# A change to a kernel

A Trainium2 kernel in raw Bass. Each change is traced through the code before it is run; then its result is given, and at the end why.

## The inputs

From the reference program:

~~~python
D_MODEL = 1024
BATCH = 1
SEQ = 256
DEPTH = 1
DEC_BATCH = 8
DEC_SEQ = 1
PAST_LEN = 2048
PAGE_SIZE = 128
N_META = 16
H_A = 4
DK_A = 128
DV_A = 128
D_A_K = H_A * DK_A
D_A_V = H_A * DV_A
H_B = 4
DK_B = 128
DV_B = 128
D_B_K = H_B * DK_B
D_B_V = H_B * DV_B
CONV_W = 4
D_CONV = 2 * D_B_K + D_B_V
CHUNK = 64
D_IN = 2 * D_A_K + 2 * D_A_V + D_CONV + 2 * H_B + D_B_V + 2 * D_MODEL
N_EXPERTS = 32
TOP_K = 4
D_FF = D_MODEL
SWIGLU_LIMIT = 7.0
SWIGLU_ALPHA = 1.702
MOE_BLOCK = 128
RMS_EPS = 1e-6
L2_EPS = 1e-6
kernel_name = "hgrn2_gdn_parallel_moe_step"
~~~

The reference program's inputs, by name, type and shape:

~~~text
x_prompt: float32 [1, 256, 1024]
x_sample: float32 [8, 1, 1024]
state_hgrn: float32 [1, 8, 4, 128, 128]
state_gdn: float32 [1, 8, 4, 128, 128]
state_conv: float32 [1, 8, 3, 1536]
meta_tokens: float32 [16, 1024]
lb_param: float32 [2, 512]
norm_mix: float32 [1, 1024]
w_in: float32 [1, 1024, 6152]
conv_w: float32 [1, 4, 1536]
a_log: float32 [1, 4]
dt_bias: float32 [1, 4]
hgrn_norm_w: float32 [1, 128]
gdn_norm_w: float32 [1, 128]
w_oa: float32 [1, 512, 1024]
w_ob: float32 [1, 512, 1024]
w_out: float32 [1, 1024, 1024]
norm_ffn: float32 [1, 1024]
w_router: float32 [1, 1024, 32]
b_router: float32 [1, 32]
w_gu: float32 [1, 32, 1024, 2048]
b_gu: float32 [1, 32, 2048]
w_down: float32 [1, 32, 1024, 1024]
b_down: float32 [1, 32, 1024]
norm_final: float32 [1024]
~~~

## The kernel

This version passes the check below. Parts that the changes do not touch are left out, as marked.

~~~python
import concourse.bass as bass
from concourse import mybir
from contextlib import ExitStack
F32 = mybir.dt.float32
BF16 = mybir.dt.bfloat16
I32 = mybir.dt.int32
U32 = mybir.dt.uint32
ALU = mybir.AluOpType
ACT = mybir.ActivationFunctionType
AX = mybir.AxisListType
RMS_EPS = 1e-6
L2_EPS = 1e-6
# ... lines 13 to 15 left out
def hybrid_decoder_step(nc, x_prompt, x_sample, state_hgrn, state_gdn, state_conv, meta_tokens, lb_param,
# ... lines 17 to 20 left out
    _, SEQ, D = x_prompt.shape
    NS = x_sample.shape[0]
    NM = meta_tokens.shape[0]
    _, _, H, DK, DV = state_hgrn.shape
# ... lines 25 to 34 left out
    TQ = T - SA
    TP = 96
    NI = T // TP
    C = 32
# ... lines 39 to 44 left out
    NBX = NE + (TQ * TOP_K) // CAP
# ... lines 46 to 61 left out
    LAST_BANKS = (5, 0, 3)
# ... lines 63 to 65 left out
    ROWS = (128, 128, NS)
    TILES = (2, 0, 1)
    TOK = (0, 128, 256)
    SMALL = 792
    DOWN0 = 16
    COMB0 = 26
    AHEAD = 4
# ... lines 73 to 75 left out
    with ctx:
# ... lines 77 to 85 left out
        x_tok = sb("x_tok", [128, NI, D])
# ... lines 87 to 89 left out
        ident = sb("ident", [128, 128])
# ... lines 91 to 94 left out
        diag = sb("diag", [128, C])
# ... lines 96 to 99 left out
        epsb = sb("epsb", [128, 1])
# ... lines 101 to 108 left out
        def wk(at, n, parts=128):
# ... lines 110 to 126 left out
        xh = wk(0, NI * D).rearrange("p (i d) -> p i d", i=NI)
# ... lines 128 to 133 left out
        b_f32 = projf[0:3 * NE, 0:3 * D]
        hid_g, hid_u, hid_s, hid = (projf[:, 512 * j:512 * j + 512] for j in range(4))
        hidT = projf[:, 2048:2560].rearrange("p (c t) -> p c t", c=4)
        y_out = projf[:, 2560:3072]
        hidT_last = projf[:, 11904:12416].rearrange("p (c t) -> p c t", c=4)
        share_last = projf[:, 13520:13520 + TQ]
# ... lines 140 to 143 left out
        share = projf[:, 13312:13312 + TQ // 2].bitcast(BF16)
        ident_bf = projf[:, 13456:13520].bitcast(BF16)
        y_parts = [a.bitcast(BF16) for a in (projf[:, 12832:13088], featf[:, 512:768], featf[:, 768:1024])]
# ... lines 147 to 150 left out
        sel_gu = projf[0:3 * NE, 12752:12752 + CAP // 2].bitcast(BF16)
        sel_dn = projf[0:3 * NE, 12784:12784 + CAP // 2].bitcast(BF16)
        nfin_b = featf[:, 1024:1024 + D]
        x2h = projf[:, 0:NI * D].rearrange("p (i d) -> p i d", i=NI)
# ... lines 155 to 160 stand in the diff
        held5 = featf[:, 512:2560]
        spA, spB = (wide[:, 2, 512 * j:512 * j + 512].rearrange("p (h v) -> p h v", h=H) for j in range(2))
        cv = [wk(3072 + 1536 * g, HT) for g in range(3)]
        g_tri = wk(0, NI * H * TP, TP).rearrange("p (i h t) -> p i h t", i=NI, h=H)
# ... lines 165 to 172 left out
        at = [0]
# ... lines 174 to 188 left out
        ss, rstd = small(NI), small(NI)
# ... lines 190 to 201 left out
        b3 = rsmall(3 * D // 2, parts=3 * NE).bitcast(BF16)
# ... lines 203 to 230 left out
        ps = ctx.enter_context(nc.psum_tensor("ps", [128, 8, 512], F32))
        psf = ps[:].rearrange("p b n -> p (b n)")
        bank = lambda j: ps[:, j, :]
        pair_dram = dram("pair_dram", [NP, C, C])
        inv_dram = dram("inv_dram", [NP, C, C])
        sg = {name: sem(name) for name in """
# ... lines 237 to 250 left out
            woa_in wob_in wout_in wout2_in wout_lo_used merged_ready oab_done mix_done x2_ready
            x2_summed x2_normed x2_high x2_rest x2_mid x2_low x2_turned xTa_ready xTb_ready lg_done sel_made route_in x2_root bias_in nfin_in
            route_consts top_exp rank_done cnt_done
            hot_built rows_picked rows_taken y_rest y_mid y_split hots_built share_turned
# ... lines 255 to 261 stand in the diff
        for owner, names in (("vector_mark", """
                eps_ready prm_ready lb_diff ab_copied ab_taken buf_taken g_pre g_ready conv_packed a_fg a_diff w_rt_ready G_taken lt_diff a_kdiff stA_diag kA_ready PT_ready MT_ready stA_packed qdec_ready kB_taken vB_taken inv_ready stB_packed stB_delta stB_diag top_diff nb_ready
                """), ("tensor_mark", """
                prm_turned ab_rows_done ab_done buf_turned vA_turned bcast_done conv_turned scA_done scB_done beta_done kA_turned kB_turned vB_turned wT_done stB_kS
# ... lines 266 to 285 left out
            def tell(self, ins, name, n=1):
                own, count = mark[name] if name in mark else (sg[name], n)
                ins.then_inc(own, 1)
                self.eng.wait_ge(own, count)
        block = ctx.enter_context(nc.Block())
        @block.sync
        def _(sp):
            sp.dma_start(x_tok[:, 0, :], x_prompt[0, 0:128, :]).then_inc(sg["x_in0"], 16)
            sp.dma_start(x_tok[:, 1, :], x_prompt[0, 128:256, :]).then_inc(sg["x_in1"], 16)
            sp.dma_start(x_tok[0:NS, 2, :], x_sample[:, 0, :]).then_inc(sg["x_in2"], 16)
            sp.dma_start(x_tok[S0:SA, 2, :], meta_tokens).then_inc(sg["x_in2"], 16)
            sp.dma_start(x_tok[SA:SE, 2, :], x_sample[:, 0, :]).then_inc(sg["x_in2"], 16)
# ... lines 298 to 345 left out
            for p in range(3):
                sp.dma_start(b_f32[NE * p:NE * p + NE, 0:2 * D], b_gu[0]).then_inc(sg["bias_in"], 16)
                sp.dma_start(b_f32[NE * p:NE * p + NE, 2 * D:3 * D], b_down[0]).then_inc(sg["bias_in"], 16)
# ... lines 349 to 353 left out
            sp.dma_start(br_b, b_router.to_broadcast([128, NE])).then_inc(sg["route_in"], 16)
# ... lines 355 to 429 left out
            nb = sp.value_load(nbi[0:1, 0:1], min_val=NE, max_val=NBX)
            for name, before in half_in[:6]:
                sp.sem_inc(sg[name], 16 * (NE - 1) - before)
            with sp.Fori(NE - 1, nb) as b:
# ... lines 434 to 446 left out
            e = expert(nb - 1)
# ... lines 448 to 456 left out
            sp.wait_ge(sg["prompt_stored"], 32)
            sp.wait_ge(sg["f_ready"], 2)
            sp.dma_start(y_prompt[0, 0:128, :], x_tok[:, 0, :]).then_inc(sg["out_stored"], 16)
            sp.wait_ge(sg["f_ready"], 3)
# ... lines 461 to 469 stand in the diff
            gp = nc.gpsimd
            def masked(out, pattern, base, mult, op=ALU.is_ge, fill=0.0):
                L(gp.affine_select(out=out, in_=out, compare_op=op, fill=fill, base=base, pattern=pattern,
                                   channel_multiplier=mult))
            L(gp.memset(ident[:], 0.0))
            masked(ident[:], [[-1, 128]], 0, 1, ALU.not_equal, 1.0)
            gp.sem_inc(sg["consts"], 1)
            L(gp.memset(w_ab[:, :, 2 * H:C], 0.0))
            L(gp.memset(ones[:], 1.0))
            L(gp.memset(tri, 1.0))
            masked(tri, [[C, NCC], [1, C]], 0, -1)
            masked(tri, [[-C, NCC], [0, C]], 0, 1)
            L(gp.memset(diag[:], 0.0))
            L(gp.memset(lead[:], 1.0))
            for m, base in ((causal, 0), (strict, -1)):
                L(gp.memset(m[:], 1.0))
                for h in range(H):
                    masked(m[C * h:C * h + C], [[1, C]], base, -1)
            for h in range(H):
                masked(diag[C * h:C * h + C], [[-1, C]], 0, 1, ALU.not_equal, 1.0)
                masked(lead[C * h:C * h + C], [[0, 1]], -S0, 1)
                masked(lead[C * h:C * h + C], [[0, 1]], SA - 1, -1)
            for g0, g1, n in ((Q_, F_, SA), (F_, G_, S0), (G_, QB_, SA), (QB_, Z_, S0), (Z_, NFT, SA)):
                L(gp.memset(proj[:, g0:g1, 0:n], 0.0))
# ... lines 494 to 499 stand in the diff
                             pattern=[[1, C], [-1, C]], channel_multiplier=0).then_inc(mark["pairX_one"][0], 1)
            pool.wait_ge(sg["stA_in"], 16)
            pool.wait_ge(*mark["a_fg"])
            for b in range(NS):
                L(gp.tensor_tensor(st4[:, b], st4[:, b], smf[:, :, b:b + 1].to_broadcast([128, H, DV]), ALU.mult))
            gp.sem_inc(mark["stA_decayed"][0], 1)
# ... lines 506 to 508 left out
            gp.tensor_tensor(flat4(G_), flat4(G_), flat4(F_), ALU.mult).then_inc(sg["silu_done"], 1)
            pool.wait_ge(sg["n_sig"], 2)
            gp.tensor_tensor(flat4(Z_), flat4(Z_), W1, ALU.mult).then_inc(sg["silu_done"], 1)
            pool.wait_ge(sg["stB_in"], 16)
            pool.wait_ge(sg["G_exps"], 2)
            for b in range(NS):
                L(gp.tensor_tensor(st4[:, b], st4[:, b], sbeg[:, :, b:b + 1].to_broadcast([128, H, DV]), ALU.mult))
            gp.sem_inc(mark["stB_decayed"][0], 1)
# ... lines 517 to 519 left out
            iot = lambda out, pattern, base, mult: L(gp.iota(out, pattern=pattern, base=base, channel_multiplier=mult,
                                                             allow_small_or_imprecise_dtypes=True))
            L(gp.memset(lower, -1.0))
            for q in range(2):
                masked(lower[:, q:q + 1], [[0, 1]], -NE * (q + 1), 1)
            gp.sem_inc(sg["route_consts"], 1)
# ... lines 526 to 531 left out
            L(gp.memset(eh3, 0.0))
            for q in range(3):
                masked(eh3[:, 0:NE], [[-1, NE]], -NE * q, 1, ALU.not_equal, 1.0)
            L(gp.memset(triT, 1.0))
# ... lines 536 to 538 left out
            L(gp.tensor_copy(ident_bf, ident[:]))
            pool.wait_ge(sg["prompt_stored"], 32)
            for a in (rank, gate, lg, selm, m8):
                L(gp.memset(a, 0.0))
            gp.sem_inc(sg["route_consts"], 1)
            L.tell(gp.memset(projf[:, 10368:10880], 0.0), "parts_zero")
            def pick(out, b, name):
                gp.tensor_copy(out, eh3[:, bass.ds(b, 1)].to_broadcast([3 * NE, CAP])).then_inc(sg[name], 1)
# ... lines 547 to 550 left out
            L.tell(gp.tensor_tensor(smp_x2h, smp_x2h, smp_parts[C:C + NS, :], ALU.subtract), "x2_rest", 2)
            pool.wait_ge(sg["x2_high"], 3)
            L.tell(gp.tensor_tensor(x2h[:, 1, :], x2h[:, 1, :], x2_parts[1][:, 0, :], ALU.subtract), "x2_rest", 3)
            pool.wait_ge(sg["x2_mid"], 2)
            L.tell(gp.tensor_tensor(smp_parts[2 * C:2 * C + NS, :], smp_x2h, smp_mid, ALU.subtract), "x2_low", 2)
            pool.wait_ge(sg["x2_mid"], 3)
            L.tell(gp.tensor_tensor(x2_parts[1][:, 2, :], x2h[:, 1, :], x2_parts[1][:, 1, :], ALU.subtract), "x2_low", 3)
            pick(sel_dn, 0, "sel_dn_ready")
            gp.sem_inc(sg["sel_dn_ready"], AHEAD)
            pool.wait_ge(sg["gate_clipped"], AHEAD + 1)
            pick(sel_gu, 1, "sel_gu_ready")
            pool.wait_ge(*mark["nb_ready"])
            nb = pool.value_load(nbi[0:1, 0:1], min_val=NE, max_val=NBX)
            with pool.Fori(1, nb) as b:
# ... lines 565 to 567 left out
                pool.wait_ge(sg["gate_clipped"], AHEAD + b + 1)
# ... lines 569 to 571 left out
        def _(pe):
# ... lines 573 to 576 left out
            tr(bank(0)[:, 0:74], prm_rows[0:74, :], ident[0:74, 0:74]).then_inc(mark["prm_turned"][0], 1)
            for i in range(NI):
                r = X_ROWS[i]
                pe.wait_ge(sg["x_normed"], i + 1)
                for k in range(KT):
                    last = tr(bank(2 + 2 * i + k // 4)[:, r * (k % 4):r * (k % 4) + r], xh[0:r, i, 128 * k:128 * k + 128],
                              ident[0:r, 0:r])
# ... lines 584 to 734 left out
            def turnA(j):
# ... lines 736 to 738 left out
                tr(bank(5)[:, 0:128], o_sb, ident[:]).then_inc(sg["oA_turned"], 1)
# ... lines 740 to 783 left out
            def turnB(j):
# ... lines 785 to 789 left out
                tr(bank(6)[:, 0:128], o_sb, ident[:]).then_inc(sg["oB_turned"], 1)
# ... lines 791 to 876 left out
            def turn_samples():
                pe.wait_ge(sg["x2_ready"], 1)
                for k in range(KT):
                    last = tr(bank(2)[:, NS * k:NS * k + NS], x_tok[0:NS, 2, 128 * k:128 * k + 128], ident[0:NS, 0:NS])
                last.then_inc(sg["x2_turned"], 1)
            LOGIT_BANK = (6, 0, 2)
            def logits(p, k0=0, k1=KT):
                i = TILES[p]
                r = ROWS[i]
                if p == 0:
                    pe.wait_ge(*mark["w_rt_ready"])
                for k in range(k0, k1):
# ... lines 889 to 892 left out
                    last = mm(bank(LOGIT_BANK[i])[0:r, 0:NE], xnT[:, k, TOK[i]:TOK[i] + r], w_rt[:, k, :],
# ... lines 894 to 896 left out
            def count_ranks(p):
                pe.wait_ge(sg["sel_made"], p + 1)
                i = TILES[p]
                r = ROWS[i]
                out = bank(7)[0:r, NE * i:NE * i + NE]
                last = mm(out, triT[0:r, 0:r], selm[0:r, i, :], start=True, stop=p == 0)
                for o in range(p):
                    ro = ROWS[TILES[o]]
# ... lines 905 to 946 left out
            for i in range(NI):
                r = ROWS[i]
# ... lines 949 to 965 left out
            def turn_rows(b):
                pe.wait_ge(sg["rows_taken"], b + 1)
                pe.sem_inc(sg["wait_passed"], 1)
                for c in range(4):
                    last = tr(turned[:, c, :], xg[:, 256 * (c // 2) + c % 2:256 * (c // 2) + 256:2], ident[:])
                last.then_inc(sg["xg_turned"], 1)
            def turn_share(b):
                pe.wait_ge(sg["hots_built"], AHEAD + b + 1)
                for i in range(NI):
                    r = ROWS[i]
                    mm(bank(7)[:, TOK[i]:TOK[i] + r], hots[:, i, :], ident_bf[:, 0:r], start=True, stop=True)
# ... lines 977 to 1012 stand in the diff
                for c in range(4):
                    last = tr(hid_T[:, c, :], hid[:, c::4], ident[:])
                last.then_inc(sg["hid_turned"], 1)
            def gate_up(b, count01, spared=False, late=False, turn=False, share_of=None, next_rows=True, add_of=None, held=False):
# ... lines 1017 to 1022 left out
                for k in range(KT):
# ... lines 1024 to 1049 left out
                    if add_of is not None and k >= 5:
                        if k == 5:
                            pe.wait_ge(sg["y_split"], AHEAD + add_of + 1)
                        combine(6 * add_of + COMB0, k - 5)
            def down(b, add_at=(0, 2, 4), turns=False, h=hidT, spared=False, y=4, late=False):
                pe.wait_ge(sg["sel_dn_ready"], AHEAD + b + 1)
                if y == 4:
                    pe.wait_ge(sg["y_ready"], AHEAD + b + 1)
                for j in range(2):
                    mm(bank(y)[64 * j:64 * j + 64, :], sel_dn, b3[:, 2048 + 512 * j:2560 + 512 * j], start=True, stop=False)
                pe.wait_ge(sg["hidT_ready"], AHEAD + b + 1)
                for k in range(KT):
# ... lines 1062 to 1080 left out
                    if k in add_at:
                        if k == add_at[0]:
                            pe.wait_ge(sg["y_split"], AHEAD + b)
                        combine(6 * b + COMB0 - 6, add_at.index(k))
# ... lines 1085 to 1090 left out
            for name in ("share_turned", "hid_turned"):
                pe.sem_inc(sg[name], AHEAD)
            pe.sem_inc(sg["gu_used"], GU0)
            pe.sem_inc(sg["down_used"], DOWN0)
            pe.sem_inc(sg["comb_taken"], COMB0)
            pe.wait_ge(sg["hot_built"], 2)
            pe.wait_ge(sg["x2_normed"], NI)
            for j in range(2):
                last = mm(bank(2)[64 * j:64 * j + 64, :], hot_f32, x2h[:, 1, 512 * j:512 * j + 512], start=False, stop=True)
# ... lines 1100 to 1109 left out
            nb = pe.value_load(nbi[0:1, 0:1], min_val=NE, max_val=NBX)
# ... lines 1111 to 1117 left out
            with pe.Fori(NE - 3, nb - 2) as b:
# ... lines 1119 to 1121 left out
            gate_up(nb - 1, 8 * NE + 16, late=True, turn=True, share_of=nb - 3, next_rows=False, add_of=nb - 3)
            down(nb - 2, (), turns=True, late=True)
            turn_share(nb - 1)
            down(nb - 1, (), h=hidT_last, spared=True, y=2)
            pe.wait_ge(sg["y_split"], AHEAD + nb - 1)
            pe.sem_inc(sg["wait_passed"], 1)
            pe.wait_ge(sg["comb_taken"], 6 * nb + COMB0 - 12)
            pe.sem_inc(sg["wait_passed"], 1)
            combine_under(0)
            pe.wait_ge(sg["share_ready"], AHEAD + nb + 1)
            pe.wait_ge(sg["y_ready"], AHEAD + nb + 1)
            combine_last(0)
            pe.wait_ge(sg["up_clipped"], nb + 1)
            combine_under(1)
# ... lines 1136 to 1141 stand in the diff
            f = nc.scalar.activation
            act.dma_start(prm_rows[0:KT, :], norm_mix.rearrange("l (k p) -> (l k) p", p=128)).then_inc(sg["prm_in"], 16)
            act.dma_start(prm_rows[8:16, :], lb_param.rearrange("r (h p) -> (r h) p", p=128)).then_inc(sg["prm_in"], 16)
            act.dma_start(prm_rows[16:64, :], conv_w.rearrange("l j (f p) -> (l j f) p", p=128)).then_inc(sg["prm_in"], 16)
# ... lines 1146 to 1148 left out
            act.dma_start(alb, a_log.to_broadcast([TP, H])).then_inc(sg["par_in"], 16)
            act.dma_start(dtb, dt_bias.to_broadcast([TP, H])).then_inc(sg["par_in"], 16)
            act.wait_ge(*mark["eps_ready"])
            L(f(smx[:, 0, 0:1], epsb[:, 0:1], ACT.Sqrt))
            for i in range(NI):
                r = X_ROWS[i]
                act.wait_ge(sg[f"x_in{i}"], 16 if i < 2 else 48)
                L(f(xh[0:r, i, :], x_tok[0:r, i, :], ACT.Square, accum_out=ss[0:r, i:i + 1]))
                L.tell(f(rstd[0:r, i:i + 1], ss[0:r, i:i + 1], ACT.Sqrt, scale=1.0 / D, bias=epsb[0:r, 0:1]), "x_summed", i + 1)
            act.wait_ge(*mark["prm_ready"])
            for i in range(NI):
                r, c0 = X_ROWS[i], X_COL[i]
                act.wait_ge(sg["x_turned"], 2 * i + 2)
                for k in range(4, KT):
                    last = f(feat[:, k, c0:c0 + r], bank(3 + 2 * i)[:, r * (k - 4):r * (k - 4) + r], ACT.Copy,
                             scale=prmT[:, k:k + 1])
# ... lines 1165 to 1187 left out
            L.tell(f(Gl, Gl, ACT.Ln, bias=1.0), "g_exp")
# ... lines 1189 to 1202 left out
            L.tell(f(wideh(2), group(F_), ACT.Sigmoid, scale=-1.0), "a_sig", 3)
            take_tiles(20, 24)
            conv_sigmoid(2)
            for g in range(2):
                act.wait_ge(sg["conv_done"], g + 1)
                L.tell(f(cvh(g), group(QB_ + H * g), ACT.Square), "sq_ready", g + 1)
# ... lines 1209 to 1212 left out
            L.tell(f(vtA, by_chunk(psf[:, 0:NCH * DV]), ACT.Copy), "vA_taken", 1)
# ... lines 1214 to 1216 left out
            for g in range(2):
                act.wait_ge(sg["l2_done"], g + 1)
                L.tell(f(cv[g], psf[:, 1536 * (1 - g):1536 * (1 - g) + HT], ACT.Ln, bias=epsb[:, 0:1]), "l2_log", g + 1)
            for g in range(2):
                L.tell(f(cv[g], cv[g], ACT.Exp, scale=-0.5), "l2_root", g + 1)
            act.wait_ge(*mark["a_diff"])
            L.tell(f(wideh(0), group(F_), ACT.Exp), "a_exp", 1)
            L.tell(f(group(F_), group(F_), ACT.Exp, scale=-1.0), "a_exp", 2)
# ... lines 1225 to 1265 left out
            def root_B(j):
                act.wait_ge(sg["oB_done"], j + 1)
                L(f(sq_out, bank(4)[:, 0:DV], ACT.Square, scale=float(DV) ** -0.5, accum_out=ssB[:, j:j + 1]))
                L.tell(f(ssB[:, j:j + 1], ssB[:, j:j + 1], ACT.Sqrt, bias=epsb[:, 0:1]), "oB_root", j + 1)
# ... lines 1270 to 1286 left out
            def square_sum(p):
                i = TILES[p]
                r = ROWS[i]
                act.wait_ge(sg["x2_ready"], 2 * p + 1)
                junk = x2h[:, i, :] if p else smp_junk
                L(f(junk, x_tok[0:r, i, :], ACT.Square, accum_out=ss[0:r, i:i + 1]))
                L.tell(f(rstd[0:r, i:i + 1], ss[0:r, i:i + 1], ACT.Sqrt, scale=1.0 / D, bias=epsb[0:r, 0:1]), "x2_summed", p + 1)
            def take_xT(p):
                i = TILES[p]
                act.wait_ge(sg["x2_turned"], 2 * p if p else 1)
                if p:
                    ins = f(xnT[:, 0:4, TOK[i]:TOK[i] + 128], bank((6, 0)[i]).rearrange("p (k t) -> p k t", k=4), ACT.Copy)
                else:
                    ins = f(xnT[:, :, TOK[i]:TOK[i] + NS], bank(2)[:, 0:KT * NS].rearrange("p (k t) -> p k t", k=KT), ACT.Copy)
                L.tell(ins, "xTa_ready", p + 1)
            def normed(p):
                i = TILES[p]
                r = ROWS[i]
                act.wait_ge(sg["x2_root"], p + 1)
                L.tell(f(x2h[:, i, :] if p else smp_x2h, x_tok[0:r, i, :], ACT.Copy, scale=rstd[0:r, i:i + 1]), "x2_normed", p + 1)
            def high(i, n):
                L.tell(f(x2_parts[i][:, 0, :], x2h[:, i, :], ACT.Copy), "x2_high", n)
            def middle(i, n):
                act.wait_ge(sg["x2_rest"], n)
                L.tell(f(x2_parts[i][:, 1, :], x2h[:, i, :], ACT.Copy), "x2_mid", n)
# ... lines 1312 to 1329 left out
            act.sem_inc(sg["y_ready"], AHEAD + 1)
            act.sem_inc(sg["hidT_ready"], AHEAD)
# ... lines 1332 to 1334 left out
            def sigmoid(b):
                act.wait_ge(sg["gate_clipped"], AHEAD + b + 1)
                f(hid_s, hid_g, ACT.Sigmoid, scale=SWIGLU_ALPHA).then_inc(sg["sig_ready"], 1)
            def take_hidT(b, out=hidT):
                act.wait_ge(sg["hid_turned"], AHEAD + b + 1)
                f(out, bank(3).rearrange("p (c t) -> p c t", c=4), ACT.Copy).then_inc(sg["hidT_ready"], 1)
            def take_y(b, last=False):
                act.wait_ge(sg["down_used"], DOWN0 + 4 * b + 4)
                act.wait_ge(sg["share_ready"], AHEAD + b + 2)
                act.wait_ge(sg["y_split"], AHEAD + b)
                g = gs_last if last else gs
                ins = f(y_out, bank(2 if last else 4), ACT.Copy, scale=g[:, 0:1])
                if not last:
                    ins = f(y_parts[0], bank(2 if last else 4), ACT.Copy, scale=g[:, 0:1])
                ins.then_inc(sg["y_ready"], 1)
                if not last:
                    act.wait_ge(sg["y_rest"], AHEAD + b + 1)
                    f(y_parts[1], y_out, ACT.Copy).then_inc(sg["y_mid"], 1)
# ... lines 1353 to 1361 left out
            sigmoid(0)
            act.wait_ge(sg["gu_used"], GU0 + KT + 5)
            take_hidT(0)
            take_rows(2)
# ... lines 1366 to 1371 stand in the diff
                take_y(b - 1)
                take_hidT(b)
                take_rows(b + 2)
            sigmoid(nb - 2)
            take_y(nb - 3)
            take_hidT(nb - 2)
            sigmoid(nb - 1)
            take_hidT(nb - 1, hidT_last)
# ... lines 1380 to 1395 stand in the diff
            L = Steps(dve, "dve_step")
            v = nc.vector
            tt, ts, stt = v.tensor_tensor, v.tensor_scalar, v.scalar_tensor_tensor
            group = lambda g: proj[:, g:g + H, :]
            flat = lambda g: proj[:, g:g + H, :].rearrange("p h t -> p (h t)")
            last_dim = lambda a: a.rearrange("p i (h o) -> p i h o", o=1)
            L.tell(v.memset(epsb[:], RMS_EPS), "eps_ready")
            dve.wait_ge(*mark["prm_turned"])
            L.tell(v.tensor_copy(prmT, bank(0)[:, 0:74]), "prm_ready")
            for i in range(NI):
                r = X_ROWS[i]
                dve.wait_ge(sg["x_summed"], i + 1)
                L(v.reciprocal(rstd[0:r, i:i + 1], rstd[0:r, i:i + 1]))
                L.tell(ts(xh[0:r, i, :], x_tok[0:r, i, :], rstd[0:r, i:i + 1], None, ALU.mult), "x_normed", i + 1)
            for i in range(NI):
# ... lines 1411 to 1413 left out
                w = prmT[:, 0:4].rearrange("p (k o) -> p k o", o=1).to_broadcast([128, 4, r])
# ... lines 1415 to 1421 left out
            L(tt(smx[:, 0, 0:H], lbt, omlb, ALU.add))
            L(v.reciprocal(smx[:, 0, 0:H], smx[:, 0, 0:H]))
            L(tt(lbt, lbt, smx[:, 0, 0:H], ALU.mult))
            L(ts(omlb, lbt, -1.0, 1.0, ALU.mult, ALU.add))
# ... lines 1426 to 1432 left out
            dtb3 = dtb.rearrange("p (o h) -> p o h", o=1).to_broadcast([TP, NI, H])
            alb3 = alb.rearrange("p (o h) -> p o h", o=1).to_broadcast([TP, NI, H])
            L(tt(Gt, ab[:, :, 0:H], dtb3, ALU.add))
# ... lines 1436 to 1439 left out
            L(tt(gt, gt, Gl, ALU.add))
            L(tt(gt, gt, alb3, ALU.mult))
            L(ts(gt, gt, -1.0, None, ALU.mult))
            L(tt(g_smp, ident[0:TP, SA:SE].rearrange("p (o b) -> p o b", o=1).to_broadcast([TP, H, NS]),
                 gt[:, 0, :].rearrange("p (h o) -> p h o", o=1).to_broadcast([TP, H, NS]), ALU.mult))
            L(v.tensor_reduce(unsampled, ident[0:TP, SA:SE], AX.X, ALU.add))
            L(ts(unsampled, unsampled, -1.0, 1.0, ALU.mult, ALU.add))
            L(ts(gt[:, 0, :], gt[:, 0, :], unsampled, None, ALU.mult))
            L(tt(g_tri, tri.rearrange("p (a b) t -> p a (b t)", a=1).to_broadcast([TP, NI * H, TP])
                 .rearrange("p (i h) t -> p i h t", i=NI), last_dim(gt).to_broadcast([TP, NI, H, TP]), ALU.mult))
# ... lines 1450 to 1456 left out
            cw = lambda j: prmT[:, 16 + FC * j:16 + FC * j + FC].rearrange("p (f o) -> p f o", o=1).to_broadcast([128, FC, NS])
            L(tt(smx, conv_pack[:, :, 0:NS], cw(CW - 1), ALU.mult))
            for j in range(CW - 1):
                L(tt(smy, bufT[:, :, :, j], cw(j), ALU.mult))
                L(tt(smx, smx, smy, ALU.add))
            for g in range(3):
                cvg = cv[g].rearrange("p (h t) -> p h t", h=H)
                L(v.memset(cvg[:, :, 0:S0], 0.0))
                for h in range(H):
# ... lines 1466 to 1468 left out
                    for s in range(1, CW):
                        w = prmT[:, 16 + FC * (CW - 1 - s) + fi:17 + FC * (CW - 1 - s) + fi]
                        L(stt(out=cvg[:, h, S0:T], in0=raw[:, fi, S0 - s:T - s], scalar=w, in1=cvg[:, h, S0:T],
                              op0=ALU.mult, op1=ALU.add))
# ... lines 1473 to 1478 left out
            L(stt(out=flat(Q_), in0=flat(Q_), scalar=SCALE, in1=W0, op0=ALU.mult, op1=ALU.mult))
            for h in range(H):
                L(ts(wideh(1)[:, h, :], wideh(1)[:, h, :], omlb[:, h:h + 1], lbt[:, h:h + 1], ALU.mult, ALU.add))
            L(tt(wideh(2), wideh(2), omlb.rearrange("p (h o) -> p h o", o=1).to_broadcast([128, H, T]), ALU.mult))
# ... lines 1483 to 1487 left out
            for h in range(H):
                L(v.tensor_tensor_scan(wideh(1)[:, h, :], keep[:], proj[:, F_ + h, :], 0.0, ALU.mult, ALU.add))
            chunked = lambda a: a.rearrange("p (n t) -> p n t", t=C)
            NN = HT // C
            L.tell(tt(chunked(flat(F_)), chunked(W1), chunked(W1)[:, :, C // 2 - 1:C // 2].to_broadcast([128, NN, C]),
                      ALU.subtract), "a_diff")
            dve.wait_ge(sg["l2_root"], 1)
            L(stt(out=flat(QB_), in0=flat(QB_), scalar=SCALE, in1=cv[0], op0=ALU.mult, op1=ALU.mult))
# ... lines 1496 to 1560 left out
            def add_outer(r, outer, added):
                dve.wait_ge(sg[outer], r + 1)
                for h in range(H):
                    st = st4[:, 4 * r:4 * r + 4, h, :]
                    tt(st, st, bank(h).rearrange("p (b v) -> p b v", b=4), ALU.add).then_inc(sg[added], 1)
            def update(S, dec, h, n, done):
                if n == 0:
                    v.tensor_copy(S[:, h, :], bank(h)[:, 0:DV]).then_inc(sg[done], 1)
                else:
                    stt(out=S[:, h, :], in0=S[:, h, :], scalar=dec[:, h, n:n + 1], in1=bank(h)[:, 0:DV],
                        op0=ALU.mult, op1=ALU.add).then_inc(sg[done], 1)
# ... lines 1572 to 1709 left out
            def select(p):
# ... lines 1711 to 1713 left out
                L(stt(out=lg[0:r, i, :], in0=bank((6, 0, 2)[i])[0:r, 0:NE], scalar=rstd[0:r, i:i + 1], in1=br_b[0:r],
                      op0=ALU.mult, op1=ALU.add))
# ... lines 1716 to 1718 left out
                L(tt(oneh[0:r], iota_e[0:r].rearrange("p (o e) -> p o e", o=1).to_broadcast([r, TOP_K, NE]),
                     i8f[0:r].rearrange("p (j o) -> p j o", o=1).to_broadcast([r, TOP_K, NE]), ALU.is_equal))
                L.tell(v.tensor_reduce(selm[0:r, i, :], oneh[0:r].rearrange("p j e -> p e j"), AX.X, ALU.add), "sel_made", p + 1)
                L(ts(selb[0:r, i], selm[0:r, i], FAR, -FAR, ALU.mult, ALU.add))
            def rest_of_first():
                dve.wait_ge(sg["x2_high"], 1)
                L.tell(tt(x2h[:, 0, :], x2h[:, 0, :], x2_parts[0][:, 0, :], ALU.subtract), "x2_rest", 1)
            def place(p):
                i = TILES[p]
                r = ROWS[i]
                dve.wait_ge(sg["rank_done"], max(p + 1, 2))
                L(tt(rank[0:r, i, 0:NE], bank(7)[0:r, NE * i:NE * i + NE], selb[0:r, i], ALU.add))
                out = (hot_smp, hot[:, 0, :], hot_f32)[p]
                ins = tt(out, iota_s[0:r, 0:CAP], rank[0:r, i, 0:1].to_broadcast([r, CAP]), ALU.is_equal)
# ... lines 1733 to 1746 left out
            L.tell(tt(x2_parts[0][:, 2, :], x2h[:, 0, :], x2_parts[0][:, 1, :], ALU.subtract), "x2_low", 1)
# ... lines 1748 to 1754 left out
            over_tiles = lambda a: a.rearrange("p (o e) -> p o e", o=1).to_broadcast([128, NI, NE])
            def build_hot(b):
                tt(hot, iota_s[:, 0:CAP].rearrange("p (o s) -> p o s", o=1).to_broadcast([128, NI, CAP]),
                   rank[:, :, bass.ds(b, 1)].to_broadcast([128, NI, CAP]), ALU.is_equal).then_inc(sg["hot_built"], 1)
            def build_hots(b):
                tt(hots, iota_s.rearrange("p (o s) -> p o s", o=1).to_broadcast([128, NI, 128]),
                   rank[:, :, bass.ds(b, 1)].to_broadcast([128, NI, 128]), ALU.is_equal)
# ... lines 1762 to 1764 left out
            for name in ("hots_built", "hid_ready", "gate_clipped", "y_rest", "y_mid", "y_split"):
                dve.sem_inc(sg[name], AHEAD)
            dve.sem_inc(sg["share_ready"], AHEAD + 1)
            dve.sem_inc(sg["comb_done"], 4 * NI)
            dve.sem_inc(sg["up_clipped"], 1)
            L.tell(tt(ge, lg, m8[:, :, 0:1].to_broadcast([128, NI, NE]), ALU.subtract), "top_diff")
# ... lines 1771 to 1774 left out
            w_norm = norm_pair.rearrange("p (d c o) -> p c d o", d=2, o=1).to_broadcast([128, 4, 2, CAP])
# ... lines 1776 to 1783 left out
            L(v.tensor_reduce(gsum, ge, AX.X, ALU.add))
            L(ts(gsum, gsum, 0.5, None, ALU.max))
            L(v.reciprocal(gsum, gsum))
            L(tt(gate[:, :, 0:NE], ge, gsum.rearrange("p (i o) -> p i o", o=1).to_broadcast([128, NI, NE]), ALU.mult))
            def hidden(b, more=True):
# ... lines 1789 to 1791 left out
                dve.wait_ge(sg["gate_clipped"], AHEAD + b + 1)
# ... lines 1793 to 1796 left out
                stt(out=hid_u, in0=hid_u, scalar=1.0, in1=hid_g, op0=ALU.add, op1=ALU.mult).then_inc(sg["gu_mult"], 1)
# ... lines 1798 to 1800 left out
            def take_share(b, out=share, g=gs):
                dve.wait_ge(sg["share_turned"], AHEAD + b + 1)
                v.tensor_copy(out, bank(7)[:, 0:TQ])
                v.tensor_reduce(g, bank(7)[:, TQ:TQ + 3], AX.X, ALU.add).then_inc(sg["share_ready"], 1)
            def split_y(b):
                dve.wait_ge(sg["y_ready"], AHEAD + b + 2)
                tt(y_out, y_out, y_parts[0], ALU.subtract).then_inc(sg["y_rest"], 1)
                dve.wait_ge(sg["y_mid"], AHEAD + b + 1)
                tt(y_parts[2], y_out, y_parts[1], ALU.subtract).then_inc(sg["y_split"], 1)
            def after_rows(b):
                dve.wait_ge(sg["rows_picked"], b)
                build_hot(b)
# ... lines 1813 to 1824 stand in the diff
                L(stt(out=ext, in0=cnt, scalar=float(n), in1=ext, op0=ALU.is_gt, op1=ALU.add))
                n += CAP
            L(v.tensor_tensor_scan(inc, ones[:, 0:NE], ext, 0.0, ALU.mult, ALU.add))
            L(tt(off, inc, ext, ALU.subtract))
            xe = [128, XB, NE]
            per_x = lambda a: a.rearrange("p (x o) -> p x o", o=1).to_broadcast(xe)
            per_e = lambda a: a.rearrange("p (o e) -> p o e", o=1).to_broadcast(xe)
# ... lines 1832 to 1835 left out
            L(v.tensor_reduce(exb, ehy, AX.X, ALU.add))
# ... lines 1837 to 1839 left out
            L(stt(out=selb, in0=over_tiles(off), scalar=float(CAP), in1=rank[:, :, 0:NE], op0=ALU.mult, op1=ALU.add))
            for i in range(NI):
                L(tt(ehy, ehx, per_e(selb[:, i, :]), ALU.mult))
                L(v.tensor_reduce(rank[:, i, NE:NE + XB], ehy, AX.X, ALU.add))
                L(tt(rank[:, i, NE:NE + XB], rank[:, i, NE:NE + XB], xoff, ALU.subtract))
                L(tt(ehy, ehx, per_e(gate[:, i, 0:NE]), ALU.mult))
                L(v.tensor_reduce(gate[:, i, NE:NE + XB], ehy, AX.X, ALU.add))
            L(ts(nblk, inc[0:1, NE - 1:NE], float(NE), None, ALU.add))
# ... lines 1848 to 1853 left out
            nb = dve.value_load(nbi[0:1, 0:1], min_val=NE, max_val=NBX)
# ... lines 1855 to 1857 left out
            with dve.Fori(2, nb - 1) as b:
# ... lines 1859 to 1862 left out
                build_hots(b - 1)
                after_rows(b + 2)
            take_share(nb - 3)
            split_y(nb - 3)
# ... lines 1867 to 1873 stand in the diff
            split_y(nb - 2)
            def add_last(i):
                r = ROWS[i]
                dve.wait_ge(sg["comb_done"], 3 * nb + 7 + i)
# ... lines 1878 to 1899 stand in the diff
def kernel(**inputs):
    import numpy as _np
    import concourse.bacc as _bacc
    from concourse import mybir as _mybir
# ... lines 1904 to 1922 left out
~~~

## The check

Each version is built for the chip and then run in the instruction-level simulator with its race detector on. The run must end, and the outputs must be finite and agree with the reference within bounds. A version can fail by a data race, a semaphore race, a deadlock, NaN or inf, wrong values, a read of memory that it has not written, or a refusal by the build. The simulator fills memory that was never written with NaN and refuses most reads of bytes that still belong to an earlier tile. The race detector takes semaphore waits and drains, with what follows from them, as order. Queue order serves between TensorE's matmuls and transposes, except in the row-tile case below; on another engine it does not order a compute instruction's write after an earlier compute instruction's read, whatever the distance. It also counts as data races, when nothing orders them, two engines on one PSUM bank and 32-partition quadrant, reads included; two matmuls from different row tiles of one tiling mode into one bank and quadrant; and two Pool instructions in which different Q7 cores both read or both write the same 16 partitions, the cores being counted from each operand's start partition. A wait on an engine's compute instruction covers its earlier compute instructions. Most reads of SBUF or PSUM bytes last written under another tensor's name are refused, padding included.

## Change 1, to the kernel above

~~~diff
--- before.py
+++ after.py
@@ -155,6 +155,11 @@
         x2_parts = [projf[:, a:a + 1536].bitcast(BF16).rearrange("p (q d) -> p q d", q=3) for a in (3072, 4608)]
         smp_parts = projf[:, 10368:10880].bitcast(BF16)
         smp_x2h = x_tok[C:C + NS, 2, :]
+        QROWS = 3 * C + NS
+        smp_q = x_tok[:, 2, 0:256]
+        nfin_q = x_tok[:, 2, 256:512]
+        quarter_sum = x_tok[:, 2, 512:640]
+        quarter = lambda c: slice(C * c, C * c + NS)
         smp_mid = projf[C:C + NS, 12832:13344].bitcast(BF16)
         smp_junk = projf[0:NS, 11904:12416].bitcast(BF16)
         held4 = [projf[:, a:a + 512] for a in (2048, 2560, 10880, 11392)]
@@ -255,7 +260,7 @@
             spare_in0 spare_in1 late_in0 late_in1 pair_norm_in
             gu_used down_used wait_passed xg_turned xg_ready sel_gu_ready sel_dn_ready b3_ready b3_less parts_zero last_in0 last_in1 last_added held_in0 held_in1
             gate_clipped up_clipped sig_ready gu_mult hid_ready hid_turned hidT_ready y_ready
-            share_ready comb_done comb_taken f_summed f_ready smp_moved out_stored
+            share_ready comb_done comb_taken f_summed f_ready smp_spread smp_squared smp_total out_stored
              act_step pool_step dve_step
         """.split()}
         mark = {}
@@ -461,9 +466,10 @@
             sp.dma_start(y_prompt[0, 128:256, 0:512], x_tok[:, 1, 0:512]).then_inc(sg["out_stored"], 16)
             sp.wait_ge(sg["f_ready"], 4)
             sp.dma_start(y_prompt[0, 128:256, 512:D], x_tok[:, 1, 512:D]).then_inc(sg["out_stored"], 16)
-            sp.wait_ge(sg["f_ready"], 6)
-            sp.dma_start(y_sample[:, 0, :], x_tok[0:NS, 2, :]).then_inc(sg["out_stored"], 16)
-            sp.wait_ge(sg["out_stored"], 64)
+            sp.wait_ge(sg["f_ready"], 5)
+            for c in range(2):
+                sp.dma_start(y_sample[:, 0, 256 * c:256 * c + 256], smp_q[quarter(c)]).then_inc(sg["out_stored"], 16)
+            sp.wait_ge(sg["out_stored"], 112)
         @block.gpsimd
         def _(pool):
             L = Steps(pool, "pool_step")
@@ -494,6 +500,8 @@
             L(gp.memset(keep[:], 1.0))
             L(gp.memset(keep[:].rearrange("p (c t) -> p c t", t=C)[:, :, 0:1], 0.0))
             gp.sem_inc(sg["consts"], 1)
+            for a, n in ((C, C), (2 * C, 2 * C)):
+                L(gp.memset(x_tok[a:a + n, 2, 0:640], 0.0))
             pool.wait_ge(sg["x_turned"], 2 * NI)
             L(gp.memset(pairX, 0.0))
             gp.affine_select(out=pairX, in_=pairX, compare_op=ALU.not_equal, fill=1.0, base=0,
@@ -977,36 +985,52 @@
                 for i in range(NI):
                     last = mm(bank(7)[:, TQ:TQ + 3], hots[:, i, :], gate_b[:, i, :], start=i == 0, stop=i == NI - 1)
                 last.then_inc(sg["share_turned"], 1)
+            def samples_add(out, by, y, start, stop):
+                for c in (0, 2, 1, 3):
+                    a, n = 64 * (c // 2), 256 * (c % 2)
+                    last = mm(out[quarter(c), 0:256], by[a:a + 64, TOK[2]:TOK[2] + NS], y[a:a + 64, n:n + 256],
+                              start=start, stop=stop)
+                return last
             def combine(taken, i):
                 pe.wait_ge(sg["comb_taken"], taken + 2 * i)
                 if i == 2:
                     pe.sem_inc(sg["wait_passed"], 1)
                 for q in range(3):
+                    if i == 2:
+                        last = samples_add(bank(5), share, y_parts[q], q == 0, q == 2)
+                        continue
                     for j in range(2):
                         r = ROWS[i]
                         last = mm(bank(5 + j)[0:r, :], share[64 * j:64 * j + 64, TOK[i]:TOK[i] + r],
                                   y_parts[q][64 * j:64 * j + 64, :], start=q == 0, stop=q == 2)
                 last.then_inc(sg["comb_done"], 1)
             def samples_under():
-                pe.wait_ge(sg["smp_moved"], 1)
-                pe.wait_ge(sg["y_ready"], AHEAD + nb)
+                pe.wait_ge(sg["comb_taken"], 6 * nb + COMB0 - 12)
                 pe.sem_inc(sg["wait_passed"], 1)
-                for j in range(2):
-                    a = 64 * j
-                    mm(bank(LAST_BANKS[2] + j)[0:NS, :], ident[a:a + NS, a:a + NS], x_tok[a:a + NS, 2, 512 * j:512 * j + 512],
-                       start=True, stop=False)
+                for c in range(4):
+                    mm(bank(LAST_BANKS[2])[quarter(c), 0:256], ident[quarter(c), quarter(c)], smp_q[quarter(c)], start=True, stop=False)
             def combine_under(i):
                 r = ROWS[i]
                 for q in range(3):
+                    if i == 2:
+                        samples_add(bank(LAST_BANKS[i]), share, y_parts[q], False, False)
+                        continue
                     for j in range(2):
                         mm(bank(LAST_BANKS[i] + j)[0:r, :], share[64 * j:64 * j + 64, TOK[i]:TOK[i] + r],
-                           y_parts[q][64 * j:64 * j + 64, :], start=q == 0 and i < 2, stop=False)
+                           y_parts[q][64 * j:64 * j + 64, :], start=q == 0, stop=False)
             def combine_last(i):
                 r = ROWS[i]
-                for j in range(2):
-                    last = mm(bank(LAST_BANKS[i] + j)[0:r, :], share_last[64 * j:64 * j + 64, TOK[i]:TOK[i] + r],
-                              y_out[64 * j:64 * j + 64, :], start=False, stop=True)
+                if i == 2:
+                    last = samples_add(bank(LAST_BANKS[i]), share_last, y_out, False, True)
+                else:
+                    for j in range(2):
+                        last = mm(bank(LAST_BANKS[i] + j)[0:r, :], share_last[64 * j:64 * j + 64, TOK[i]:TOK[i] + r],
+                                  y_out[64 * j:64 * j + 64, :], start=False, stop=True)
                 last.then_inc(sg["comb_done"], 1)
+            def samples_total():
+                pe.wait_ge(sg["smp_squared"], 1)
+                mm(bank(LAST_BANKS[2] + 1)[:, 0:1], quarter_sum[0:QROWS], ss[0:QROWS, 2:3], start=True, stop=True) \
+                    .then_inc(sg["smp_total"], 1)
             def turn_hid(b):
                 pe.wait_ge(sg["hid_ready"], AHEAD + b + 1)
                 pe.sem_inc(sg["wait_passed"], 1)
@@ -1136,6 +1160,7 @@
             combine_last(1)
             combine_under(2)
             combine_last(2)
+            samples_total()
         @block.scalar
         def _(act):
             L = Steps(act, "act_step")
@@ -1366,6 +1391,10 @@
             act.wait_ge(*mark["nb_ready"])
             nb = act.value_load(nbi[0:1, 0:1], min_val=NE, max_val=NBX)
             act.wait_ge(sg["gu_used"], GU0 + KT + 6)
+            act.wait_ge(sg["smp_spread"], 1)
+            for c in range(4):
+                act.dma_start(nfin_q[quarter(c)], norm_final[256 * c:256 * c + 256].rearrange("(a d) -> a d", a=1)
+                              .to_broadcast([NS, 256])).then_inc(sg["nfin_in"], 16)
             act.dma_start(nfin_b, norm_final.rearrange("(a d) -> a d", a=1).to_broadcast([128, D])).then_inc(sg["nfin_in"], 16)
             with act.Fori(1, nb - 2) as b:
                 sigmoid(b)
@@ -1380,16 +1409,17 @@
             take_y(nb - 2)
             L(f(smx[:, 0, 0:1], epsb[:, 0:1], ACT.Sqrt))
             take_y(nb - 1, True)
-            for i in range(NI):
-                r = ROWS[i]
-                if i < 2:
-                    act.wait_ge(sg["last_added"], i + 1)
-                    x = x_tok[0:r, i, :]
-                else:
-                    act.wait_ge(sg["comb_done"], 3 * nb + 9)
-                    x = psf[0:r, 512 * LAST_BANKS[i]:512 * LAST_BANKS[i] + D]
-                L(f(x2h[0:r, i, :], x, ACT.Square, accum_out=ss[0:r, i:i + 1]))
-                L.tell(f(rstd[0:r, i:i + 1], ss[0:r, i:i + 1], ACT.Sqrt, scale=1.0 / D, bias=epsb[0:r, 0:1]), "f_summed", i + 1)
+            for i in range(2):
+                act.wait_ge(sg["last_added"], i + 1)
+                L(f(x2h[:, i, :], x_tok[:, i, :], ACT.Square, accum_out=ss[:, i:i + 1]))
+                L.tell(f(rstd[:, i:i + 1], ss[:, i:i + 1], ACT.Sqrt, scale=1.0 / D, bias=epsb[:, 0:1]), "f_summed", i + 1)
+            act.wait_ge(sg["comb_done"], 3 * nb + 9)
+            L.tell(f(x2h[0:QROWS, 0, 0:256], bank(LAST_BANKS[2])[0:QROWS, 0:256], ACT.Square, accum_out=ss[0:QROWS, 2:3]), "smp_squared")
+            act.wait_ge(sg["smp_total"], 1)
+            L.tell(f(rstd[:, 2:3], bank(LAST_BANKS[2] + 1)[:, 0:1], ACT.Sqrt, scale=1.0 / D, bias=epsb[:, 0:1]), "f_summed", 3)
+            act.wait_ge(sg["f_ready"], 5)
+            for c in range(2, 4):
+                act.dma_start(y_sample[:, 0, 256 * c:256 * c + 256], smp_q[quarter(c)]).then_inc(sg["out_stored"], 16)
             act.wait_ge(sg["conv_stored"], 144)
         @block.vector
         def _(dve):
@@ -1813,12 +1843,18 @@
             def add_back(done):
                 for i in range(NI):
                     dve.wait_ge(sg["comb_done"], done + i + 1)
+                    if i == 2:
+                        tt(smp_q[0:QROWS], smp_q[0:QROWS], bank(5)[0:QROWS, 0:256], ALU.add).then_inc(sg["comb_taken"], 2)
+                        continue
                     for j in range(2):
-                        r = ROWS[i]
-                        x = x_tok[0:r, i, 512 * j:512 * j + 512]
-                        tt(x, x, bank(5 + j)[0:r, :], ALU.add).then_inc(sg["comb_taken"], 1)
+                        x = x_tok[:, i, 512 * j:512 * j + 512]
+                        tt(x, x, bank(5 + j), ALU.add).then_inc(sg["comb_taken"], 1)
             hidden(0)
             after_rows(2)
+            for c in range(1, 4):
+                L(v.tensor_copy(smp_q[quarter(c)], x_tok[0:NS, 2, 256 * c:256 * c + 256]))
+            L.tell(v.tensor_copy(quarter_sum.rearrange("p (d t) -> p d t", d=4),
+                                 diag.rearrange("p (o t) -> p o t", o=1).to_broadcast([128, 4, C])), "smp_spread")
             L(ts(ext, cnt, float(CAP), None, ALU.is_gt))
             n = 2 * CAP
             while n < TQ:
@@ -1867,7 +1903,6 @@
             build_hots(nb - 2)
             add_back(3 * nb + 3)
             hidden(nb - 1, False)
-            L.tell(v.tensor_copy(x_tok[64:64 + NS, 2, 512:D], x_tok[0:NS, 2, 512:D]), "smp_moved", 1)
             take_share(nb - 2)
             build_hots(nb - 1)
             take_share(nb - 1, share_last, gs_last)
@@ -1878,22 +1913,22 @@
                 L.tell(tt(x_tok[0:r, i, :], x_tok[0:r, i, :], psf[0:r, 512 * LAST_BANKS[i]:512 * LAST_BANKS[i] + D], ALU.add),
                        "last_added", i + 1)
             def last_root(i):
-                r = ROWS[i]
                 dve.wait_ge(sg["f_summed"], i + 1)
-                L(v.reciprocal(rstd[0:r, i:i + 1], rstd[0:r, i:i + 1]))
-            def weigh(i, j, n):
-                r = ROWS[i]
-                half = slice(512 * j, 512 * j + 512)
-                x = x_tok[0:r, i, half] if i < 2 else bank(LAST_BANKS[i] + j)[0:r, :]
-                L.tell(stt(out=x_tok[0:r, i, half], in0=x, scalar=rstd[0:r, i:i + 1], in1=nfin_b[0:r, half],
-                           op0=ALU.mult, op1=ALU.mult), "f_ready", n)
+                L(v.reciprocal(rstd[:, i:i + 1], rstd[:, i:i + 1]))
+            def weigh(i, j):
+                x = x_tok[:, i, 512 * j:512 * j + 512]
+                L.tell(stt(out=x, in0=x, scalar=rstd[:, i:i + 1], in1=nfin_b[:, 512 * j:512 * j + 512],
+                           op0=ALU.mult, op1=ALU.mult), "f_ready", 2 * i + j + 1)
             add_last(0)
             add_last(1)
-            dve.wait_ge(sg["nfin_in"], 16)
-            for i in range(NI):
+            dve.wait_ge(sg["nfin_in"], 80)
+            for i in range(2):
                 last_root(i)
-                weigh(i, 0, 2 * i + 1)
-                weigh(i, 1, 2 * i + 2)
+                weigh(i, 0)
+                weigh(i, 1)
+            last_root(2)
+            L.tell(stt(out=smp_q[0:QROWS], in0=bank(LAST_BANKS[2])[0:QROWS, 0:256], scalar=rstd[0:QROWS, 2:3], in1=nfin_q[0:QROWS],
+                       op0=ALU.mult, op1=ALU.mult), "f_ready", 5)
 _INS = ["x_prompt", "x_sample", "state_hgrn", "state_gdn", "state_conv", "meta_tokens", "lb_param", "norm_mix",
         "w_in", "conv_w", "a_log", "dt_bias", "hgrn_norm_w", "gdn_norm_w", "w_oa", "w_ob", "w_out", "norm_ffn",
         "w_router", "b_router", "w_gu", "b_gu", "w_down", "b_down", "norm_final"]
~~~

### Trace

1. Hunks in order.
- Names: `QROWS` = 3·32+8 = 104; `smp_q`, `nfin_q`, `quarter_sum` are columns 0:256, 256:512, 512:640 of `x_tok[:, 2]`; `quarter(c)` is partitions 32c..32c+8.
- Semaphores: `smp_moved` out; `smp_spread`, `smp_squared`, `smp_total` in.
- SP: two `y_sample` quarter stores after `f_ready` 5; `out_stored` 112.
- Pool: memsets of `x_tok[32:64]` and `x_tok[64:128]`, tile 2, columns 0:640.
- PE: `samples_add` writes four quarters of one bank; used by `combine` (bank 5), `combine_under` and `combine_last` (bank 3); `samples_under` rewritten; `samples_total` into bank 4.
- PE: call of `samples_total`.
- ACT: wait on `smp_spread`, four `nfin_q` loads.
- ACT: tail split; two stores after `f_ready` 5.
- DVE: `add_back` i=2 over 104 rows; spread copies; `quarter_sum` copy.
- DVE: `smp_moved` copy removed.
- DVE: final weigh, `nfin_in` 80, `f_ready` 5.

2. Do the counts meet? `out_stored`: three prompt stores (48), two SP and two ACT sample stores, 7·16 = 112, the total of all. `nfin_in`: 4·16+16 = 80, also the full total. `f_ready`: `2*i+j+1` gives 1..4, the sample weigh gives 5. `comb_taken`: the i=2 branch adds 2 at once, so a block still adds 6, and waits `taken + 2*i` fall on even values. `comb_done` keeps one increment per combine. All consistent.

3. Do the Pool memsets race with the input loads? SP writes `x_tok[S0:SA, 2, :]` (meta tokens) and `x_tok[SA:SE, 2, :]` with `.then_inc(sg["x_in2"], 16)`. The new memsets write partitions 32:128, columns 0:640, and stand before `pool.wait_ge(sg["x_turned"], 2 * NI)`, so no printed Pool wait orders them after `x_in2`. An overlap exists only if SE > 32. S0, SA, SE are left out. Printed hints: `lead[C*h:C*h+C]` is masked with `-S0` and `SA - 1`, inside a 32-row chunk. NI = 3 and TP = 96 give T = 288; N_META = 16 and NS = 8 give S0 = 8, SA = 24, SE = 32, and TQ = T − SA = 264 = 256+8, which matches `TOK` and `ROWS`. The loads end at partition 31; no overlap. The partition starts 32 and 64 with 32 and 64 rows sit on quadrant edges.

4. Who writes rows 8:32, 40:64, 72:96 of `smp_q` and `nfin_q`? Rows 8:32 come from the input loads, finite. Rows 32:128 come from the memsets; 32:40 later from `smp_x2h`. The memsets are `L` steps, and later Pool increments such as `route_consts` follow them. SBUF reads over `0:QROWS` are therefore written.

5. Are PSUM gaps written? `add_back` reads `bank(5)[0:QROWS, 0:256]`, while `samples_add` writes only rows 32c..32c+8. The other rows hold the i=1 combine output, written over 128 rows under the one name `ps`. Finite junk accumulates into gap rows of `smp_q`. Bank 3 was fully written by the `hid_T` transposes. No unwritten read in these banks.

6. Does the junk reach the norm? `samples_total` contracts `quarter_sum[0:104]` with `ss[0:104, 2:3]`. `diag[p, t]` is 1 where p mod 32 = t, repeated four times, so output row m sums ss rows with the same residue. Rows 32c+0..7 sum only sample rows. Junk rows multiply by zero, harmless while finite. `scale=1.0 / D` then covers four quarters of 256. Correct.

7. Do the spread copies collide with `smp_x2h = x_tok[32:40, 2, :]`? The copy c=1 overwrites its columns 0:256. Pool's last read is `x2_low` 2, ACT's is in the middle split. DVE runs `hidden(0)` first, which follows the first gate_up on gathered rows; the exact waits are left out. `after_rows(2)` waits on `rows_picked` 2. The ACT loads into `nfin_q[0:8]` overwrite columns 256:512 of rows 0:8 only after `smp_spread`, which follows copy c=1 through `L`. `quarter_sum` overwrites columns 512:640 after copy c=2, an `L` step that waits on itself. Those two close; the first rests on unprinted lines.

8. Do two row tiles meet in one bank and quadrant inside `samples_add`? By hand, order (0, 2, 1, 3):
- c=0: a=0, n=0, operand rows 0:64, out partitions 0:8.
- c=2: a=64, n=0, rows 64:128, out 64:72.
- c=1: a=0, n=256, rows 0:64, out 32:40.
- c=3: a=64, n=256, rows 64:128, out 96:104.
Each quadrant always gets the same row tile over q = 0..2. Feature mapping: half j = c//2, offset 256·(c%2), which equals column 256c. Each `start` clears only its own quadrant, as the Trainium skill's page "PSUM — Partial Sum Buffer" describes the zero region.

9. Against the earlier combines in bank 5? `combine(i=0,1)` writes bank 5 from row tile 0, all quadrants; then c=2, c=3 write quadrants 2, 3 from row tile 64. Between stand `comb_done`, the DVE add, and `pe.wait_ge(comb_taken, taken + 4)`, with the added `wait_passed` increment. In the other direction the next block's i=0 waits on `taken`, which includes the +2. Ordered through semaphores.

10. Bank 3 in the tail. `samples_under` writes quadrant c from operand rows 32c:32c+8, a tile of at most 32 rows by 32 columns at position (32c, 32c). `samples_add` then writes the same quadrants with 64-row tiles: quadrant 1 from row 0 after row 32, quadrant 3 from row 64 after row 96. The check counts such pairs when they belong to one tiling mode; here 32-row and 64-row tiles differ. `combine_under(2)` and `combine_last(2)` keep the mapping of step 8; the latter is fp32, same rows. The pair across modes is covered by TensorE queue order, matmuls completing in program order per the Trainium skill's page "TensorE: Matmul & The Clock Gate".

11. Waits lost from `samples_under`: `smp_moved` and `y_ready >= AHEAD + nb`. Bank 3's last ACT reader is `take_hidT(nb-1)`, covered by `hidT_ready` in `down(nb - 1)`. The `y_ready` wait guarded bank 4, which `samples_under` no longer writes; the PE also waits `y_ready >= AHEAD + nb + 1` before `combine_last(0)`. Is `smp_q` final? `6*nb + COMB0 - 12` equals 6(nb−2)+26, all add_backs for blocks 0..nb−3, the same value already waited before `combine_under(0)`.

12. Bank 4 and the tail on ACT and DVE. `samples_total` writes bank 4 after `smp_squared`, which follows `take_y(nb-2)` on ACT. ACT's Square reads bank 3 after `comb_done` 3nb+9; DVE reads it after `f_summed` 3. The Square writes `x2h[0:104, 0, 0:256]` after the `L`-waited i=0 write. `rstd[:, 2:3]` is written on all 128 rows before the reciprocal. The final stt overwrites `smp_q` after the PE read, via `comb_done`, `smp_squared`, `f_summed`. One PSUM tensor input only. The free-size-1 fp32 matmul and 104-row operands start at partition 0.

13. No certain fault was found. The riskiest new access is the pair of bank 3 writes from `samples_under` and `samples_add`, closed by their differing tiling modes and PE order; in bank 5 the row-tile switch is closed by `pe.wait_ge(sg["comb_taken"], taken + 2 * i)`. The overwrite of `smp_x2h` comes next, and a data race would be the likeliest failure. The version should pass.

Verdict before the run: it passes the check (chance of passing: 66 in 100).

### Result

The version passed the check. It also gave the right result on a Trainium2 chip.

## Why change 1 passed

A near version failed with a data race:

~~~text
PsumBankConflict: PSUM bank conflict (core 0): PE WRITE(ps) and the earlier PE WRITE(ps) both use PSUM bank 4, partitions 0-31, and nothing orders them: the earlier instruction is PE instruction #4696 and engine PE is only synchronized with PE instructions through #4695. PSUM collision: two Tensor Engine matmuls from different row tiles (stationary operands at SBUF partitions 0 and 32, tiling mode 32x128) write the same PSUM bank quadrant (partitions 0-127 and 0-127) without ordering. The PE array runs different row tiles of one tiling mode concurrently; on trn2 this is NRT error 1004 (PSUM_COLLISION) at 4 or more fp32 columns per matmul and silently wrong sums at 1-2 columns.
[cut]
~~~

From that version to this one:

~~~diff
--- before.py
+++ after.py
@@ -1030,7 +1030,6 @@
             def samples_total():
                 pe.wait_ge(sg["smp_squared"], 1)
-                for c in range(4):
-                    last = mm(bank(LAST_BANKS[2] + 1)[:, 0:1], quarter_sum[quarter(c)], ss[quarter(c), 2:3], start=c == 0, stop=c == 3)
-                last.then_inc(sg["smp_total"], 1)
+                mm(bank(LAST_BANKS[2] + 1)[:, 0:1], quarter_sum[0:QROWS], ss[0:QROWS, 2:3], start=True, stop=True) \
+                    .then_inc(sg["smp_total"], 1)
             def turn_hid(b):
                 pe.wait_ge(sg["hid_ready"], AHEAD + b + 1)
~~~

The place most exposed was `samples_total`, which sums the four quarters' squares into bank 4 (`LAST_BANKS[2] + 1` = 3 + 1). The rule comes from the message and from the Trainium skill's page "PSUM — Partial Sum Buffer": two matmuls from different row tiles of one tiling mode must not write one bank and quadrant without ordering, and TensorE queue order does not supply it.

The near version issued four matmuls with `quarter_sum[quarter(c)]` as the stationary operand, starting at partitions 0, 32, 64 and 96, each writing all 128 partitions of bank 4. The message names stationary operands at partitions 0 and 32 in mode 32x128, which are c = 0 and c = 1. No wait stands between them. The message states the harm on trn2: silently wrong sums at 1-2 columns, and this output has one column. The near version on a chip: not run.

The line that keeps it right is the single `mm(..., quarter_sum[0:QROWS], ss[0:QROWS, 2:3], start=True, stop=True)`. One matmul over 104 rows from partition 0 leaves no second row tile. It also contracts the gap rows, so these must be finite: the Square over `0:QROWS` writes those rows of `ss` from what earlier TensorE writes left in bank 3 (those lines are left out), the copy from `diag` fills `quarter_sum` on all 128 partitions, and `diag` keeps gap rows out of the sample rows. `pe.wait_ge(sg["smp_squared"], 1)` orders it after the write of `ss`.

The trace in hindsight. Steps 8 to 10 decided it, with 6 and 12; none asked the row-tile question of bank 4, where the near version failed.

Step 2, "three prompt stores (48)... 7·16 = 112", counts only printed stores. The passing `out_stored` 64 is three prompt stores and one sample store, so 48 + 4·16 = 112 stands. Step 9 calls the `wait_passed` increment in `combine` "added"; the diff shows it as an unchanged line. 

Steps 3, 5 and 7 rested on left-out lines (S0, SA, SE; `hid_T` in bank 3; the waits in `hidden`). Step 10 leaned on completion order across tiling modes; the page cited does not state that for bank collisions. The pass settles steps 3, 7 and 10 for the check; the chip run gave right values on these inputs.

To carry over. When a change spreads rows over several partition quadrants and sums them on TensorE, list for each matmul the stationary operand's start partition and the bank and quadrants it writes. Two different starts of one tiling mode into the same bank and quadrant need ordering beyond queue order, while one matmul over all the rows needs its gap rows written and finite.
